# A change to a kernel

A Trainium2 kernel in raw Bass. Each change is traced through the code before it is run; then its result is given, and at the end why.

## The inputs

From the reference program:

~~~python
D_MODEL = 1024
BATCH = 1
SEQ = 128
DEPTH = 2
DEC_BATCH = 1
DEC_SEQ = 512
PAST_LEN = 128
GRID_W = 64
NORM_EPS = 1e-6
D_FF = 4 * D_MODEL
N_EVEN = (DEPTH + 1) // 2
N_ODD = DEPTH // 2
HEAD_DIM = 64
A_HEADS = 8
A_KV_HEADS = 2
A_WIDTH = A_HEADS * HEAD_DIM
A_KV_WIDTH = A_KV_HEADS * HEAD_DIM
Q_BLOCK = 128
ROPE_THETA = 10000.0
ATTN_SCALE = HEAD_DIM ** -0.5
B_HEADS = 8
B_DK = 64
B_DV = 64
B_FDIM = B_HEADS * B_DK
B_VDIM = B_HEADS * B_DV
B_CHUNK = 64
AB_SIZES = (A_WIDTH, A_KV_WIDTH, A_KV_WIDTH, B_FDIM, B_FDIM, B_FDIM, B_VDIM, B_VDIM)
AB_IN = A_WIDTH + 2 * A_KV_WIDTH + 3 * B_FDIM + 2 * B_VDIM
AB_OUT = A_WIDTH + B_VDIM
C_N = 64
C_HEADS = D_MODEL // C_N
DECAY_LORA = 64
AAA_LORA = 64
GATE_LORA = 128
LN_X_EPS = 64e-5
kernel_name = 'hybrid_dit_gqa_hgrn2_rwkv7_step'
~~~

The reference program's inputs, by name, type and shape:

~~~text
x_prompt: float32 [1, 128, 1024]
x_sample: float32 [1, 512, 1024]
cache_attn_k: float32 [1, 1, 128, 2, 64]
cache_attn_v: float32 [1, 1, 128, 2, 64]
state_hgrn_fwd: float32 [1, 1, 8, 64, 64]
state_hgrn_bwd: float32 [1, 1, 8, 64, 64]
state_rwkv_fwd: float32 [1, 1, 16, 64, 64]
state_rwkv_bwd: float32 [1, 1, 16, 64, 64]
c: float32 [1, 1024]
c_ctx: float32 [1024]
ada_w: float32 [2, 1024, 6144]
ada_b: float32 [2, 6144]
norm1_w: float32 [2, 1024]
norm2_w: float32 [2, 1024]
ab_w_in: float32 [1, 1024, 3328]
ab_w_out: float32 [1, 1024, 1024]
attn_q_norm: float32 [1, 64]
attn_k_norm: float32 [1, 64]
hgrn_lb: float32 [2, 512]
hgrn_g_norm: float32 [1, 64]
rwkv_mix: float32 [1, 6, 1024]
rwkv_wr: float32 [1, 1024, 1024]
rwkv_wk: float32 [1, 1024, 1024]
rwkv_wv: float32 [1, 1024, 1024]
rwkv_wo: float32 [1, 1024, 1024]
rwkv_w0: float32 [1, 2, 1024]
rwkv_w1: float32 [1, 2, 1024, 64]
rwkv_w2: float32 [1, 2, 64, 1024]
rwkv_a0: float32 [1, 2, 1024]
rwkv_a1: float32 [1, 2, 1024, 64]
rwkv_a2: float32 [1, 2, 64, 1024]
rwkv_g1: float32 [1, 1024, 128]
rwkv_g2: float32 [1, 128, 1024]
rwkv_k_k: float32 [1, 1024]
rwkv_k_a: float32 [1, 1024]
rwkv_r_k: float32 [1, 16, 64]
rwkv_ln_w: float32 [1, 1024]
rwkv_ln_b: float32 [1, 1024]
mlp_w1: float32 [2, 1024, 4096]
mlp_w2: float32 [2, 4096, 1024]
~~~

## The kernel

This version passes the check below. Parts that the changes do not touch are left out, as marked.

~~~python
from contextlib import ExitStack
import numpy as np
import concourse.bass as bass
from concourse import mybir
F32 = mybir.dt.float32
F32R = mybir.dt.float32r
ALU = mybir.AluOpType
ACT = mybir.ActivationFunctionType
AXX = mybir.AxisListType.X
P = 128
D = 1024
KT = D // P
NS, NP_ = 512, 128
T = NS + NP_
# ... lines 15 to 26 left out
C_ID, C_MEAN, C_BD64, C_ROPE, C_RWKV, C_HGRN, C_SEL, C_DIAG, C_OFF, C_I64, C_SCAN, C_END = (
    0, 128, 256, 384, 512, 768, 1024, 1026, 1282, 1346, 1410, 1410 + T + 1)
def constants():
# ... lines 30 to 32 left out
    c[:, C_MEAN:C_MEAN + P] = 1.0 / D
# ... lines 34 to 56 left out
    both = np.stack([np.cos(ang), np.sin(ang)]).astype(np.float32)
    both = np.repeat(both, 2, axis=2)
    both = np.concatenate([both, both], axis=2)
# ... lines 60 to 63 left out
U_X, U_H = 0, 8
# ... lines 65 to 72 left out
HGROUPS = 4
WB = 2048
HN = T // 2
# ... lines 76 to 78 left out
M_HL = M_HH + 4 * 7 * HN
M_SUM = M_HL + 4 * 8 * HN
# ... lines 81 to 84 left out
def program(nc, a, o):
    with ExitStack() as ctx:
# ... lines 87 to 92 left out
        PC = sb("param_cols", [P, 3, P])
        ADAS = sb("ada", [P, LAYERS, 48, 2])
        SC = sb("silu_c", [P, 2, KT])[:, :, :]
        SCW = sb("silu_c_rows", [P, KT, 32])[:, :, :]
# ... lines 97 to 99 left out
        EPSC = sb("eps_cols", [P, 4])
        NGATE = sb("negative_gate", [P, KT, 2])[:, :, :]
        PS = ctx.enter_context(nc.psum_tensor("psum", [P, 8, 512], F32))
        sems = {}
        def S(name):
            if name not in sems:
                sems[name] = ctx.enter_context(nc.semaphore(name))
            return sems[name]
        def unit(u, n=1):
            return AR[:, u * T:(u + n) * T] if n == 1 else AR[:, u * T:(u + n) * T].rearrange("p (u t) -> p u t", u=n)
        def flat(off, n):
            return AR[:, off:off + n]
        def pair(b, n=T):
            return PS[:, b:b + 2, :].rearrange("p b n -> p (b n)")[:, 0:n]
        def con(c, n=P):
            return CON[:, c:c + n]
        ident = con(C_ID)
        bd64 = con(C_BD64)
        GROUPS = ((0, NS), (NS, NP_))
# ... lines 119 to 123 left out
        def mm(out, lhsT, rhs, start=True, stop=True, shared=False):
            return nc.tensor.matmul(out, lhsT, rhs, start=start, stop=stop, skip_group_check=shared)
# ... lines 126 to 132 left out
        V, A, G = nc.vector, nc.scalar, nc.gpsimd
        def log_exp_tables():
            A.preload_act_table_set("natural_log_exp_and_others")
        def cols(w, c0, n):
            return w[:, c0:c0 + n].rearrange("(k p) n -> p k n", p=P)
# ... lines 138 to 191 left out
        def load_blocks(sp, name, after=lambda i: None, skip=0):
            for i, (w, kt, n, _) in enumerate(stages[name]):
                if i < skip:
                    continue
# ... lines 196 to 206 left out
                after(i)
# ... lines 208 to 217 left out
        def products(pe, name, act, each=None, after=lambda n: None):
            n = first_tile[name]
            for i, (_, kt, cn, tiles) in enumerate(stages[name]):
# ... lines 221 to 223 left out
                for kind, j, _x in tiles:
# ... lines 225 to 227 left out
                    for k in range(kt):
# ... lines 229 to 231 left out
                        if n in fast_of:
# ... lines 233 to 240 left out
                            last = mm(PS[:, pb + 1, 0:NP_], w[:, k, 128 * j:128 * j + 128], act(i, k)[:, NS:T], **se)
                        elif kind == "cm":
                            lw = w[:, k, 128 * j:128 * j + 128]
                            mm(PS[:, pb, 0:NS], lw, act(i, k)[:, 0:NS], **se)
                            last = mm(PS[:, pb + 1, 0:NP_], lw, act(i, k)[:, NS:T], **se)
                        elif kind == "tm":
                            last = mm(PS[:, pb, 0:cn], act(i, k)[:, 128 * _x:128 * _x + 128], w[:, k, :], **se)
                        else:
                            last = mm(PS[:, pb, 0:128], act(i, k)[:, 128 * _x:128 * _x + 128], w[:, k, 128:256], **se)
                    last.then_inc(S("tile_product"), 1)
                    after(n)
# ... lines 252 to 293 left out
                return PROJ_W[q % 2], PROJ_W[2 if q % 2 == 0 else 3 + half],                     lambda k: PROJ_H[half][:, k, 0:NS], lambda k: PROJ_L[half][:, k, 0:NS], x0
            w = OUT_W[int(name[-1])]
            l = int(name[-1])
            return w[q % 2], w[2 + q % 2], lambda k: OUT_H[l][k], lambda k: OUT_L[l][k], x0
        def fast_raw(f):
            n, i, j = fast_n[f]
            name = next(x for x in FAST if first_tile[x] <= n < first_tile[x] + sum(len(b[3]) for b in stages[x]))
            b = first_block[name] + i
            return name, n, b, slot(b, KT, stages[name][i][2])[:, :, 128 * j:128 * j + 128]
        def fast_high(act, f):
            name, n, b, raw = fast_raw(f)
            act.wait_ge(loaded(b), loaded_at[b])
            if f - fast_first[name] >= 2:
                act.wait_ge(S("tile_product"), fast_n[f - 2][0] + 1)
            A.activation(fast_operands(name, n)[0], raw, ACT.Copy).then_inc(S("fast_high"), 1)
        def fast_low(dve, f):
            name, n, _b, raw = fast_raw(f)
            w = fast_operands(name, n)
            dve.wait_ge(S("fast_high"), f + 1)
            V.tensor_tensor(w[1], raw, w[0], ALU.subtract).then_inc(S("fast_low"), 1)
        def tile_at(name, n):
            return next(t for m, _i, t in tile_list(name) if m == n)
        AROW = flat(U_S * T, 1024).rearrange("p (s n) -> p s n", s=2)
        def late(l, b):
            return l == 1 or b >= ADA_FIRST
        LATE = [(0, b) for b in range(ADA_FIRST, 12)] + [(1, b) for b in range(12)]
        AROWS = [AROW, flat((U_S + 12) * T, 1024).rearrange("p (s n) -> p s n", s=2)]
        def ada_bank(l, b):
            return 4 if late(l, b) else 6 + b % 2
        def ada_rows_pe(pe, l, b):
            i = first_block["ada1"] + LATE.index((l, b)) if late(l, b) else first_block["ada0"] + b
            pe.wait_ge(loaded(i), loaded_at[i])
            w = slot(i, 8, 512)
            if late(l, b):
                pe.wait_ge(S("ada_cols"), 12 * l + b)
            elif b >= 2:
                pe.wait_ge(S("ada_cols"), b - 1)
            for k in range(KT):
                st = 32 * (k % 4)
                last = mm(PS[st:st + 32, ada_bank(l, b), :], SCW[:, k, :], w[:, k, :], start=k < 4, stop=k >= 4)
            last.then_inc(S("tile_product"), 1)
        def ada_turn_pe(pe, l, b):
            pe.wait_ge(S("ada_rows"), 12 * l + b + 1)
            for j in range(4):
                ins = nc.tensor.transpose(PS[:, ada_bank(l, b), 128 * j:128 * j + 128],
                                          AROWS[late(l, b)][:, b % 2, 128 * j:128 * j + 128], ident)
            ins.then_inc(S("ada_turned"), 1)
        def ada_act(act, l, b):
            act.wait_ge(S("tile_product"), (first_tile["ada1"] + LATE.index((l, b)) if late(l, b) else first_tile["ada0"] + b) + 1)
            if b >= 2:
                act.wait_ge(S("ada_turned"), 12 * l + b - 1)
            A.activation(AROWS[late(l, b)][:, b % 2, :], PS[:, ada_bank(l, b), :], ACT.Copy).then_inc(S("ada_rows"), 1)
        def ada_cols(dve, l, b):
            dve.wait_ge(S("ada_turned"), 12 * l + b + 1)
            parts = PS[:, ada_bank(l, b), :].rearrange("p (m q x) -> p m x q", m=4, q=4)[:, :, 0:2, :]
            V.tensor_reduce(ADAS[:, l, 4 * b:4 * b + 4, :], parts, AXX, ALU.add).then_inc(S("ada_cols"), 1)
        def ada_pe(pe, l):
            pe.wait_ge(S("silu_rows"), 1)
            for b in range(ADA_FIRST):
                ada_rows_pe(pe, l, b)
                if b == 1:
                    norm_pe(pe, 0)
                if b:
                    ada_turn_pe(pe, l, b - 1)
            ada_turn_pe(pe, l, ADA_FIRST - 1)
        def ada_dve(dve, step, l, b0, b1):
            ADA = ADAS[:, l, :, :]
            dve.wait_ge(S("ada_cols"), 12 * l + b1)
            m = slice(4 * b0, 4 * b1)
            bias = PC[:, 0, R_ADAB + 48 * l + 4 * b0:R_ADAB + 48 * l + 4 * b1]
            for g in range(2):
                step(V.tensor_tensor(ADA[:, m, g], ADA[:, m, g], bias, ALU.add))
            for w, (row, q) in enumerate(((R_N1, 8), (R_N2, 32))):
                if not 4 * b0 <= q < 4 * b1:
                    continue
                for g in range(2):
                    step(V.scalar_tensor_tensor(GAIN[:, 2 * l + w, :, g], ADA[:, q:q + 8, g], 1.0,
                                                PC[:, 0, row + 8 * l:row + 8 * l + 8], ALU.add, ALU.mult))
# ... lines 372 to 382 stand in the diff
                pool.wait_ge(S("norm_square"), 8 * i + k + 1)
                if k > 1:
                    pool.wait_ge(S("norm_squares_added"), 6 * i + k - 1)
                G.tensor_tensor(total, a0 if k == 1 else total, (a0, a1)[k % 2], ALU.add).then_inc(S("norm_squares_added"), 1)
        def norm_rms(act, step, i):
            log_exp_tables()
            act.wait_ge(S("norm_sum"), i + 1)
            r = unit(U_S + 2)
            step(A.activation(r, pair(4), ACT.Ln, bias=EPSC[:, 0:1]))
            A.activation(r, r, ACT.Exp, scale=-0.5).then_inc(S("norm_rms"), 1)
        def norm_act(act, step, i, w):
            H = unit(U_H, 8)
            sh = 0 if w == 0 else 24
            for k in range(KT):
                act.wait_ge(S("norm_scaled"), 8 * i + k + 1)
                if w == 1 and k >= 2:
                    act.wait_ge(S("norm_split"), 8 * (i // 2) + k - 1)
                for g, (t0, n) in enumerate(GROUPS):
                    dst = (NTMP[:, k % 2, :] if w else H[:, k, :])[:, t0:t0 + n]
                    ins = A.activation(dst, unit(U_S + 3 + k % 2)[:, t0:t0 + n], ACT.Identity,
                                       scale=GAIN[:, i, k, g:g + 1], bias=ADAS[:, i // 2, sh + k, g:g + 1])
                ins.then_inc(S("norm_out"), 1)
                if i == 2 and k:
                    scale_act(act, 0, k - 1)
        def norm_pe(pe, i):
            pe.wait_ge(S("norm_squares_added"), 6 * i + 6)
            for x, last in ((unit(NORM_AT[i][2]), False), (unit(NORM_AT[i][1]), True)):
                if last:
                    pe.wait_ge(S("norm_square"), 8 * i + 8)
                mm(PS[:, 4, 0:NS], con(C_MEAN), x[:, 0:NS], start=not last, stop=last)
                ins = mm(PS[:, 5, 0:NP_], con(C_MEAN), x[:, NS:T], start=not last, stop=last)
            ins.then_inc(S("norm_sum"), 1)
        def norm_scale(dve, i, which):
            X = unit(U_X, 8)
            for k in which:
                dve.wait_ge(S("norm_rms"), i + 1)
                if k >= 2:
                    dve.wait_ge(S("norm_out"), 8 * i + k - 1)
                V.tensor_tensor(unit(U_S + 3 + k % 2), X[:, k, :], unit(U_S + 2), ALU.mult).then_inc(S("norm_scaled"), 1)
        def norm_dve(dve, i):
            if i == 0:
                norm_scale(dve, i, range(2, KT))
                return
# ... lines 426 to 436 stand in the diff
            if i == 1 and k == 0:
                for q in range(2):
                    dve.wait_ge(S(f"hgrn_final_out{q}"), 2 * 32)
            split(dve, "norm_high", "norm_split", NTMP[:, k % 2, :], NH[:, k, :], NL[:, k, :])
        NH = in_arena("norm_high", M_NH, [P, KT, T], F32R)[:, :, :]
        NL = in_arena("norm_low", M_NL, [P, KT, T], F32R)[:, :, :]
        NTMP = in_arena("norm_whole", M_HH, [P, 2, T])[:, :, :]
        HBH = in_arena("hidden_high", M_HH, [P, 4, 7, HN], F32R)[:, :, :, :]
        HRAW = in_arena("hidden", M_HL, [P, 4, 8, HN])[:, :, :, :]
        HBL = in_arena("hidden_low", M_HL, [P, 4, 8, HN], F32R)[:, :, :, :]
        WRAW = in_arena("weights", M_RAW, [P, 2, WB])[:, :, :]
        WHI = in_arena("weights_high", M_WH, [P, 2, WB], F32R)[:, :, :]
        WLO = in_arena("weights_low", M_WL, [P, 2, WB], F32R)[:, :, :]
        SUMS = in_arena("weight_sums", M_SUM, [P, 4, 4, P])[:, :, :, :]
        W0H, W0L = (in_arena(f"first_{x}", M_W0 + 1024 * q, [P, KT, P], F32R)[:, :, :] for q, x in enumerate(("high", "low")))
        def block_of(w, kt):
            return w.rearrange("p (k n) -> p k n", k=kt)
        BLOCKS = [(grp, kind, b) for grp in range(HGROUPS) for kind in ("up", "down") for b in range(4)]
        NBLK = len(BLOCKS)
        UPS, TILES = 4 * HGROUPS, 8 * HGROUPS
        FIRST_STEPS = [(0, 0), (0, 1)] + [s for k in range(KT - 2) for s in ((1, k), (0, k + 2))] + [(1, KT - 2), (1, KT - 1)]
        split_n = {}
        H_B11, H_B12, H_B21, H_B22, H_T1, H_T3, H_T2, H_T4 = range(8)
        W_A11, W_S1, W_S2, W_A12, W_S3, W_S4, W_A22 = range(7)
        S_OF = {W_S3: 0, W_S1: 1, W_S2: 2, W_S4: 3}
        R_OF = {W_A11: 0, W_A12: 2, W_A22: 3}
        Q_OF = {1: (W_A11, H_B11), 5: (W_S1, H_T1), 6: (W_S2, H_T2), 2: (W_A12, H_B21), 7: (W_S3, H_T3), 3: (W_S4, H_B22), 4: (W_A22, H_T4)}
        WALK = [(0, q, 0, 3) for q in (1, 5, 2, 3)] + [(0, q, 3, 4) for q in (1, 2)]
        WALK += [(0, 6, 0, 4), (0, 5, 3, 4), (0, 3, 3, 4), (0, 7, 0, 4), (1, 1, 0, 4), (0, 4, 0, 4)]
        for i in (1, 2):
            WALK += [(i, q, 0, 4) for q in (5, 6, 2, 7, 3)] + [(i + 1, 1, 0, 4), (i, 4, 0, 4)]
        WALK += [(3, q, 0, 4) for q in (5, 6, 2, 7, 3, 4)]
        DONE = [(i, q) for i, q, _k0, k1 in WALK if k1 == 4]
        PREPARED = [(0, j) for j in range(7)] + [(i + 1, Q_OF[q][0]) for i, q in DONE if i < 3]
        SUMS_DONE = [max(n for n, (i, j) in enumerate(PREPARED) if i == d and j in S_OF) + 1 for d in range(4)]
        def group_n(l, grp):
            return HGROUPS * l + grp
        def done_n(l, grp, i, q):
            return 28 * group_n(l, grp) + DONE.index((i, q)) + 1
        def prepared_n(l, grp, i, j):
            return 28 * group_n(l, grp) + PREPARED.index((i, j)) + 1
        def bank_of(i, q):
            if i == 0 and q == 3:
                return 3
            return 4 * (i % 2) + {1: 0, 6: 0, 7: 0, 4: 0, 5: 1, 3: 1, 2: 2}[q]
        def tiles_of(x, g):
            return x[:, g % 2, :].rearrange("p (j k n) -> p j k n", j=2, k=KT)
        def slots_of(x):
            return x.rearrange("p s (j k n) -> p (s j) k n", j=4, k=4)
        def quarters(g):
            return WRAW[:, g % 2, :].rearrange("p (k r n) -> p r k n", k=4, r=4)
        def split(dve, high_sem, low_sem, x, high, low):
            split_n[high_sem] = split_n.get(high_sem, 0) + 1
            V.tensor_copy(high, x).then_inc(S(high_sem), 1)
            dve.wait_ge(S(high_sem), split_n[high_sem])
            V.tensor_tensor(low, x, high, ALU.subtract).then_inc(S(low_sem), 1)
        def mlp_sp(sp, l):
            for n, (grp, kind, b) in enumerate(BLOCKS):
                g = NBLK * l + n
                if n >= 2:
                    before, what, i = BLOCKS[n - 2]
                    if what == "up":
                        sp.wait_ge(S("mlp_weights_low"), UPS * l + 4 * before + i + 1)
                    else:
                        sp.wait_ge(S("slot_low"), 28 * group_n(l, before) + max(x for x, (d, _j) in enumerate(PREPARED) if d == i) + 1)
                if kind == "up":
                    c = 1024 * grp + 256 * b
                    src = a["mlp_w1"][l][:, c:c + 256]
                else:
                    src = a["mlp_w2"][l][1024 * grp:1024 * grp + 1024, 256 * b:256 * b + 256]
                sp.dma_start(WRAW[:, g % 2, :].rearrange("p (k n) -> p k n", k=KT), src.rearrange("(k p) n -> p k n", p=P))\
                    .then_inc(S(f"mlp_loaded{g % 2}"), 16)
        def wait_loaded(eng, g):
            eng.wait_ge(S(f"mlp_loaded{g % 2}"), 16 * (g // 2 + 1))
        def mlp_pe(pe, l):
            def up(grp, b):
                g = NBLK * l + 8 * grp + b
                wh, wl = (tiles_of(x, g) for x in (WHI, WLO))
                if grp == 0 and b == 0:
                    pe.wait_ge(S("first_low"), l + 1)
                    for j, k in FIRST_STEPS:
                        if j == 0:
                            pe.wait_ge(S("norm_split"), KT * l + k + 1)
# ... lines 520 to 522 left out
                        for term, (w, x) in enumerate(((high, NH), (high, NL), (low, NH))):
                            for g2 in range(2):
                                ins = mm(PS[:, 2 * j + g2, 0:HN], w, x[:, k, HN * g2:HN * g2 + HN],
# ... lines 526 to 530 left out
                for j in range(2):
# ... lines 532 to 534 left out
                    else:
                        pe.wait_ge(S("down_evacuated"), done_n(l, grp - 1, 2, 4))
                    for k in range(KT):
                        for term, (w, x) in enumerate(((wh, NH), (wh, NL), (wl, NH))):
                            for g2 in range(2):
                                ins = mm(PS[:, 2 * j + g2, 0:HN], w[:, j, k, :], x[:, k, HN * g2:HN * g2 + HN],
                                         start=k == 0 and term == 0, stop=k == KT - 1 and term == 2)
                    ins.then_inc(S("up_product"), 1)
            def down(grp):
                h = 16 * group_n(l, grp)
                for i, q, k0, k1 in WALK:
                    slot_, o = Q_OF[q]
                    bank = bank_of(i, q)
                    if k0 == 0:
                        pe.wait_ge(S("slot_low"), prepared_n(l, grp, i, slot_))
                        if q in (6, 7, 4):
                            pe.wait_ge(S("down_evacuated"), done_n(l, grp, i, {6: 1, 7: 6, 4: 7}[q]))
                        elif q == 3 and i:
                            pe.wait_ge(S("down_evacuated"), done_n(l, grp, i, 5))
                        elif i == 0:
                            pe.wait_ge(S("up_evacuated"), TILES * l + 8 * grp + (7 if q in (1, 5) else 8))
                        elif i >= 2:
                            pe.wait_ge(S("down_evacuated"), done_n(l, grp, i - 2, 4))
                        elif group_n(l, grp):
                            pe.wait_ge(S("down_evacuated"), 28 * group_n(l, grp))
                    if i == 0:
                        last = {H_B11: 1, H_B21: 2, H_B22: 2, H_T1: 3, H_T3: 3, H_T2: 4, H_T4: 4}[o]
                        pe.wait_ge(S("hidden_split"), h + 12 + (last if k1 == 4 else 0))
                    wh, wl = (slots_of(x)[:, slot_] for x in (WHI, WLO))
                    for k in range(k0, k1):
                        xh, xl = HBH[:, k, o - (o > H_B12), :], HBL[:, k, o, :]
                        for term, (w, x) in enumerate(((wh, xh), (wh, xl), (wl, xh))):
                            ins = mm(PS[:, bank, 0:HN], w[:, k, :], x, start=k == 0 and term == 0 and (q in (1, 5, 2) or bank == 3),
# ... lines 568 to 570 left out
            for grp in range(HGROUPS):
# ... lines 572 to 576 left out
        def up_high(act, l, grp, b):
# ... lines 578 to 581 left out
            elif grp:
                act.wait_ge(S("down_product"), done_n(l, grp - 1, 3, (2, 4)[b]))
# ... lines 584 to 594 left out
        def slot_high(act, l, grp, i, j):
            wait_loaded(act, NBLK * l + 8 * grp + 4 + i)
            if i:
                q = next(q for q, (x, _o) in Q_OF.items() if x == j)
                act.wait_ge(S("down_product"), done_n(l, grp, i - 1, q))
            else:
                act.wait_ge(S("up_product"), TILES * l + 8 * grp + (6 if j < 4 else 7 if j < 6 else 8))
            if j in S_OF:
                act.wait_ge(S("weight_sums"), 3 * (4 * group_n(l, grp) + i) + {W_S3: 1, W_S1: 1, W_S2: 2, W_S4: 3}[j])
            A.activation(slots_of(WHI)[:, j], slot_raw(l, grp, i, j), ACT.Copy).then_inc(S("slot_high"), 1)
        def slot_low(dve, l, grp, i, j):
            dve.wait_ge(S("slot_high"), prepared_n(l, grp, i, j))
            V.tensor_tensor(slots_of(WLO)[:, j], slot_raw(l, grp, i, j), slots_of(WHI)[:, j], ALU.subtract)\
                .then_inc(S("slot_low"), 1)
        def weight_sums(dve, l, grp, i, part):
            g, n = NBLK * l + 8 * grp + 4 + i, 3 * (4 * group_n(l, grp) + i)
            w = quarters(g)
            if part == 0:
                wait_loaded(dve, g)
                if n:
                    dve.wait_ge(S("slot_low"), 28 * group_n(l, grp - (i == 0)) + SUMS_DONE[i - 1])
                V.tensor_tensor(SUMS[:, 0:2], w[:, 0:4:3], w[:, 1:2].broadcast_to([P, 2, 4, P]), ALU.add)\
                    .then_inc(S("weight_sums"), 1)
            else:
                dve.wait_ge(S("weight_sums"), n + part)
                V.tensor_tensor(SUMS[:, 1 + part], SUMS[:, part], w[:, (0, 2)[part - 1]], ALU.add).then_inc(S("weight_sums"), 1)
        def mlp_first_block(dve, l):
            g = NBLK * l
            wait_loaded(dve, g)
            raw = block_of(WRAW[:, g % 2, :], KT)[:, :, 0:P]
            V.tensor_copy(W0H, raw).then_inc(S("first_high"), 1)
            dve.wait_ge(S("first_high"), l + 1)
            V.tensor_tensor(W0L, raw, W0H, ALU.subtract).then_inc(S("first_low"), 1)
        def second_tile_high(act, l):
            g = NBLK * l
            raw, high = raw_tiles(g)[:, :, 1, :], tiles_of(WHI, g)[:, 1]
            A.activation(high, raw, ACT.Copy).then_inc(S("mlp_weights_high"), 1)
        def second_tile_low(dve, l):
            g = NBLK * l
            raw, high, low = raw_tiles(g)[:, :, 1, :], tiles_of(WHI, g)[:, 1], tiles_of(WLO, g)[:, 1]
            dve.wait_ge(S("mlp_weights_high"), UPS * l + 1)
            V.tensor_tensor(low, raw, high, ALU.subtract).then_inc(S("mlp_weights_low"), 1)
        def mlp_act(act, step, l):
            def hidden(grp, b, j):
                t = 8 * grp + 2 * b + j
                act.wait_ge(S("up_product"), TILES * l + t + 1)
                h = HRAW[:, b, 2 * j:2 * j + 2, :]
                A.activation(h, PS[:, 2 * j:2 * j + 2, 0:HN], ACT.Relu).then_inc(S("up_evacuated"), 1)
                act.wait_ge(S("up_evacuated"), TILES * l + t + 1)
                A.activation(h, h, ACT.Square).then_inc(S("hidden_raw"), 1)
                act.wait_ge(S("hidden_raw"), TILES * l + t + 1)
                if j == 0:
                    A.activation(HBH[:, b, 0, :], HRAW[:, b, H_B11, :], ACT.Copy).then_inc(S("hidden_high"), 1)
                else:
                    A.activation(HBH[:, b, 1:3, :], HRAW[:, b, H_B21:H_B22 + 1, :], ACT.Copy).then_inc(S("hidden_high"), 1)
            def sums_high(grp, b, part):
                act.wait_ge(S("hidden_sums"), 2 * (4 * group_n(l, grp) + b) + part + 1)
                A.activation(HBH[:, b, 3 + 2 * part:5 + 2 * part, :], HRAW[:, b, 4 + 2 * part:6 + 2 * part, :], ACT.Copy)\
                    .then_inc(S("hidden_high"), 1)
            for grp in range(HGROUPS):
                for b in range(4):
                    if b < 3:
                        up_high(act, l, grp, b + 1)
                    else:
                        for j in range(4):
                            slot_high(act, l, grp, 0, j)
                    hidden(grp, b, 0)
                    if b == 3:
                        slot_high(act, l, grp, 0, W_S3)
                        slot_high(act, l, grp, 0, W_S4)
                    hidden(grp, b, 1)
                    for part in range(2):
                        sums_high(grp, b, part)
                slot_high(act, l, grp, 0, W_A22)
                for i, q in DONE:
                    if i < 3:
                        slot_high(act, l, grp, i + 1, Q_OF[q][0])
                    elif q == 2 and grp + 1 < HGROUPS:
                        up_high(act, l, grp + 1, 0)
                    if l == 0 and grp + 1 == HGROUPS and i and q == 5:
# ... lines 675 to 682 stand in the diff
            V.tensor_scalar(NGATE, ADAS[:, l, 40:48, :], -1.0, None, ALU.mult).then_inc(S("negative_gate"), 1)
            dve.wait_ge(S("negative_gate"), l + 1)
            def hidden(grp, b):
                h, n = HRAW[:, b], 4 * group_n(l, grp) + b
                dve.wait_ge(S("hidden_raw"), TILES * l + 8 * grp + 2 * b + 2)
                V.tensor_tensor(h[:, H_T1:H_T3 + 1, :], h[:, H_B11:H_B22 + 1:3, :], h[:, H_B12:H_B12 + 1, :].broadcast_to([P, 2, HN]), ALU.subtract)\
                    .then_inc(S("hidden_sums"), 1)
                dve.wait_ge(S("hidden_sums"), 2 * n + 1)
                dve.wait_ge(S("hidden_high"), 4 * n + 1)
                V.tensor_tensor(HBL[:, b, H_B11, :], h[:, H_B11, :], HBH[:, b, 0, :], ALU.subtract).then_inc(S("hidden_split"), 1)
                step(V.scalar_tensor_tensor(h[:, H_T2, :], h[:, H_T1, :], -1.0, h[:, H_B22, :], ALU.mult, ALU.subtract))
                V.scalar_tensor_tensor(h[:, H_T4, :], h[:, H_T2, :], -1.0, h[:, H_B21, :], ALU.mult, ALU.subtract).then_inc(S("hidden_sums"), 1)
                dve.wait_ge(S("hidden_sums"), 2 * n + 2)
                dve.wait_ge(S("hidden_high"), 4 * n + 2)
                V.tensor_tensor(HBL[:, b, H_B21:H_B22 + 1, :], h[:, H_B21:H_B22 + 1, :], HBH[:, b, 1:3, :], ALU.subtract).then_inc(S("hidden_split"), 1)
                for part in range(2):
                    if b == 3 and part:
                        evacuate(grp, 0, 1)
                    dve.wait_ge(S("hidden_high"), 4 * n + 3 + part)
                    o = slice(4 + 2 * part, 6 + 2 * part)
                    V.tensor_tensor(HBL[:, b, o, :], h[:, o, :], HBH[:, b, 3 + 2 * part:5 + 2 * part, :], ALU.subtract).then_inc(S("hidden_split"), 1)
            def add(i, row, half, bank):
                m = 2 * i + row
                gate = NGATE if row else ADAS[:, l, 40:48, :]
                for g, t0, t1 in ((0, 0, HN),) if half == 0 else ((0, HN, NS), (1, NS, T)):
                    x, c = X[:, m, t0:t1], t0 - HN * half
                    ins = V.scalar_tensor_tensor(x, PS[:, bank, c:c + t1 - t0], gate[:, m, g:g + 1], x, ALU.mult, ALU.add)
                return ins
            def evacuate(grp, i, q):
                n = done_n(l, grp, i, q)
                dve.wait_ge(S("down_product"), n)
                if n > 1:
                    dve.wait_ge(S("down_evacuated"), n - 1)
                bank = bank_of(i, q)
                if i == 0 and q == 5:
                    add(i, 0, 1, bank)
                row, half = {1: (0, 0), 2: (0, 0), 6: (0, 1), 3: (0, 1), 5: (1, 1), 7: (1, 1), 4: (1, 0)}[q]
                add(i, row, half, bank).then_inc(S("down_evacuated"), 1)
            for grp in range(HGROUPS):
                for b in range(4):
                    if b < 3:
                        up_low(dve, l, grp, b + 1)
                    else:
                        for part in range(3):
                            weight_sums(dve, l, grp, 0, part)
                        for j in range(6):
                            slot_low(dve, l, grp, 0, j)
                    hidden(grp, b)
                for i, q in DONE:
                    if (i, q) != (0, 1):
                        evacuate(grp, i, q)
                    else:
                        slot_low(dve, l, grp, 0, W_A22)
                    if i < 3:
                        if q == 1:
                            weight_sums(dve, l, grp, i + 1, 0)
                        elif q in (5, 2) and DONE.index((i, q)) == 7 * i + 1:
                            weight_sums(dve, l, grp, i + 1, 1)
                            weight_sums(dve, l, grp, i + 1, 2)
                        slot_low(dve, l, grp, i + 1, Q_OF[q][0])
                    elif q == 7 and grp + 1 < HGROUPS:
                        up_low(dve, l, grp + 1, 0)
        def in_dve(dve, step):
            H = unit(U_H, 8)
            for k in range(KT):
                dve.wait_ge(S("norm_out"), k + 1)
                step(V.tensor_copy(IN_T[:, k % 2, :], H[:, k, 0:NS]))
                V.tensor_tensor(IN_L[:, k, :], H[:, k, 0:NS], IN_T[:, k % 2, :], ALU.subtract).then_inc(S("in_split"), 1)
            f0 = fast_first["in"]
            fast_low(dve, f0)
            dve.wait_ge(S("in_split"), KT)
            dve.wait_ge(S("tile_product"), fast_n[f0][0])
            for k in range(KT):
                V.tensor_copy(IN_H[:, k, 0:NS], H[:, k, 0:NS]).then_inc(S("fast_x"), 1)
            n0 = first_tile["in"]
            fast_low(dve, f0 + 1)
            for n in range(n0 + 11, n0 + 31):
                i, x = n - n0, tile_at("in", n)[2]
                if i < 30:
# ... lines 762 to 770 left out
                elif i >= 23:
                    dve.wait_ge(S("gate_sigmoid"), i - 22)
                    V.tensor_tensor(unit(x), pair(2 * (n % 2)), unit(U_S + n % 2), ALU.mult).then_inc(S("tile_evacuated"), 1)
        def out_x(name, k):
            return unit((U_MIX if name == "out0" else U_R) + k)[:, 0:NS]
        def residual_dve(dve, name, gate):
            ADA = ADAS[:, int(name[-1]), :, :]
            X = unit(U_X, 8)
# ... lines 779 to 795 left out
        def out_splits_act(act, step, name):
# ... lines 797 to 802 left out
            for k in range(KT):
                if k < 6:
                    fast_high(act, f0 + 2 + k)
                norm_square(act, i, k, "tile_evacuated", first_tile[name] + k + 1)
            norm_rms(act, step, i)
        def evac_act(act, name, func, tm_dst, after=lambda n: None, gated=lambda x: False):
            first_gated = first_tile["in"] + 23
            for n, i, (kind, j, x) in tile_list(name):
                act.wait_ge(S("tile_product"), n + 1)
                pb = 2 * (n % 2)
                if gated(x) and kind == "cm":
                    if n - first_gated >= 2:
                        act.wait_ge(S("tile_evacuated"), n - 1)
                    A.activation(unit(U_S + n % 2), pair(pb), ACT.Sigmoid).then_inc(S("gate_sigmoid"), 1)
                    if n + 2 in fast_of and fast_raw(fast_of[n + 2])[0] == name:
                        fast_high(act, fast_of[n + 2])
                    continue
                if kind == "cm":
                    ins = A.activation(unit(x), pair(pb), func(x))
# ... lines 822 to 827 left out
                after(n)
# ... lines 829 to 838 left out
        def qk_act(act, step, n):
            i = n - first_tile["in"]
            if 10 <= i < 15:
# ... lines 842 to 845 left out
                A.activation(unit(U_S + k % 2), unit(U_Q + QK_TILES[k]), ACT.Square).then_inc(S("qk_square"), 1)
            if i == 11:
                log_exp_tables()
            if 11 <= i < 16:
# ... lines 850 to 854 left out
                step(A.activation(r, pair(4), ACT.Ln, bias=EPSC[:, 0:1]))
# ... lines 856 to 868 left out
        def qk_pe(pe, n):
            i = n - first_tile["in"]
            if 11 <= i < 16:
# ... lines 872 to 877 left out
                mm(PS[:, 5, 0:NP_], bd64, sq[:, NS:T]).then_inc(S("qk_sum"), 1)
            if 13 <= i < 18:
# ... lines 880 to 883 left out
                mm(PS[:, 6, 0:NS], con(C_ROPE), unit(U_Q + QK_TILES[k])[:, 0:NS]).then_inc(S("qk_swapped"), 1)
# ... lines 885 to 908 left out
        HALF = [slice(0, 64), slice(64, 128)]
# ... lines 910 to 913 left out
        def attn_pe(pe):
            def scores(m):
# ... lines 916 to 918 left out
                for c0, n, b in ((0, NS, 0), (NS, NP_, 1)) if t < 4 else ((T, NP_, 0),):
                    for h, r in enumerate(HALF):
                        ins = mm(PS[:, 2 * h + b, 0:n], unit(U_Q + hp)[r, 128 * t:128 * t + 128], KD[r, hp // 2, c0:c0 + n])
# ... lines 922 to 954 left out
        def attn_dve(dve, step):
            def row_max(m):
                k = keys_of(ATT[m][1])
                dve.wait_ge(S("att_scores"), m + 1)
                for h in range(2):
                    st = att_small(m, h)
                    step(V.tensor_reduce(st[:, 0:1], pair(2 * h, k), AXX, ALU.max))
# ... lines 962 to 982 left out
        def attn_act(act):
            def exps(m):
# ... lines 985 to 987 left out
                for h in range(2):
                    st = att_small(m, h)
                    act.wait_ge(S("att_max"), 2 * m + h + 1)
                    A.activation(PR[m % 2][:, h, 0:k], pair(2 * h, k), ACT.Exp, scale=ATTN_SCALE, bias=st[:, 1:2],
# ... lines 992 to 1033 left out
        def hgrn_pe(pe):
# ... lines 1035 to 1092 left out
            def norm(p):
# ... lines 1094 to 1096 left out
                mm(PS[:, 7, 0:NP_], bd64, ON[:, 1, NS:T]).then_inc(S("hgrn_o_sum"), 1)
# ... lines 1098 to 1121 left out
        def hgrn_dve(dve, step):
# ... lines 1123 to 1143 left out
            def mask(m):
# ... lines 1145 to 1147 left out
                for d in range(2):
                    ins = V.tensor_tensor(HGM[:, m % 2, d, :, :], PS[:, 0:2, 128 * d:128 * d + 128],
                                          con(C_HGRN + 128 * d).unsqueeze(1).broadcast_to([P, 2, 128]), ALU.mult)
                ins.then_inc(S("hgrn_masked"), 1)
            def states(m):
# ... lines 1153 to 1160 left out
                for x in range(2):
                    if 2 * i + x == 7:
                        continue
# ... lines 1164 to 1208 left out
        def hgrn_act(act, step):
            act.wait_ge(S("kv_stored"), 32)
            def logs(p):
                if p:
                    act.wait_ge(S("hgrn_staged"), 2 * p)
                for d in range(2):
                    A.activation(HT[:, d, :], h_key(p, d), ACT.Ln).then_inc(S("hgrn_log"), 1)
# ... lines 1216 to 1233 left out
            def square(p):
                act.wait_ge(S("hgrn_o"), p + 1)
                A.activation(ON[:, 1, :], ON[:, 0, :], ACT.Square).then_inc(S("hgrn_o_square"), 1)
            def rms(p):
                act.wait_ge(S("hgrn_o_sum"), p + 1)
                step(A.activation(ON[:, 1, :], pair(6), ACT.Ln, bias=EPSC[:, 0:1]))
# ... lines 1240 to 1428 left out
        def run_iteration(n, order, tasks, side=None, aux={}):
            for entry in order:
# ... lines 1431 to 1433 left out
                if not first <= m < NB:
                    continue
# ... lines 1436 to 1462 left out
        def rwkv_pe(pe):
            before = [None]
            def wide(lhsT, rhs):
                mm(PS[:, 6, 0:NS], lhsT, rhs[:, 0:NS])
                return mm(PS[:, 7, 0:NP_], lhsT, rhs[:, NS:T])
# ... lines 1468 to 1472 left out
            def lora(w, c0, t0, n):
                for d, r in enumerate(HALF):
                    for h in range(2):
                        ins = mm(PS[HALF[h], 6 + d, c0:c0 + n], LW[r, w, 64 * h:64 * h + 64], MID[r, w, t0:t0 + n])
                return ins
            def side(item):
# ... lines 1479 to 1482 left out
                if kind in LORA:
                    pe.wait_ge(S("rwkv_weights"), 64 * (q + 1))
                    if kind == "prompt":
                        lora(0, 0, NS, NP_)
                        lora(1, NP_, NS, NP_).then_inc(S("rwkv_lora"), 1)
# ... lines 1488 to 1515 left out
                elif kind == "values":
                    for t in range(TT_):
                        ins = nc.tensor.transpose(pair(6)[:, 128 * t:128 * t + 128], RV[:, t, 128 * q:128 * q + 128], ident)
                    ins.then_inc(S("rwkv_values_psum"), 1)
            def to_token(bank, c0, lhsT, rhs):
                for hh, d, h in ALL8:
                    ins = mm(PS[HALF[d], bank + h, c0 + 64 * hh:c0 + 64 * hh + 64], lhsT[HALF[h], d, hh, :], rhs[HALF[h], d, hh, :])
                return ins
            def to_home(bank, c0, lhsT, rhs):
                for hh, d, h in ALL8:
                    ins = mm(PS[HALF[h], bank + d, c0 + 64 * hh:c0 + 64 * hh + 64], lhsT[HALF[d], h, hh, :], rhs[HALF[d], h, hh, :])
                return ins
            def on_token(bank, lhsT, rhs):
                for hh, h, d in ALL8:
                    c0 = 128 * h + 64 * hh
                    ins = mm(PS[HALF[d], bank, c0:c0 + 64], lhsT[HALF[d], h, hh, :], rhs[HALF[d], h, hh, :])
                return ins
            def from_keys(m, c0, lhsT, rhs):
                for hh, d, h, c in units_of(m):
                    ins = mm(PS[HALF[d], h, c0 + 64 * hh:c0 + 64 * hh + 64], lhsT(d, c, HALF[h]), rhs(d, c, HALF[h]))
# ... lines 1536 to 1577 left out
            def off_diagonal(m):
# ... lines 1579 to 1581 left out
                for hh, h, d in ALL8:
                    c0 = 128 * h + 64 * hh
                    last = mm(PS[HALF[d], 2, c0:c0 + 64], QO[m % 2][HALF[d], h, 0, hh, :], DD[HALF[d], h, 1, hh, :])
                    c0 = 128 * step_of(d, hh) + 64 * h
                    ins = mm(PS[HALF[d], 3, c0:c0 + 64], KB[m % 2][HALF[1 - d], h, d, hh, 0:64], UV[m % 2][HALF[1 - d], step_of(d, hh), 2 * d + h, :])
                last.then_inc(S("b_product"), 1)
# ... lines 1588 to 1652 left out
        def rwkv_act(act, step):
# ... lines 1654 to 1658 left out
            def side(item):
                kind, q = item
                if kind in LORA:
# ... lines 1662 to 1666 left out
                    for w in range(2) if kind == "prompt" else ("wa".index(kind),):
                        for d in range(2):
                            col = (R_W0, R_A0)[w] + 8 * d + q
                            bias = PC[:, 1, col:col + 1]
                            if kind == "prompt":
                                ins = A.activation((SW, AD)[w][d][:, NS:T], PS[:, 6 + d, NP_ * w:NP_ * w + NP_], ACT.Sigmoid, bias=bias)
                            else:
                                ins = A.activation((SW, AD)[w][d][:, 0:NS], PS[:, 6 + d, :], ACT.Sigmoid, bias=bias)
                    ins.then_inc(S("rwkv_sig"), 1)
                elif kind == "k_sum":
                    log_exp()
                    act.wait_ge(S("rwkv_k_max"), q + 1)
                    step(A.activation(RT, RT, ACT.Ln, scale=64.0 * LN_LIFT))
                    A.activation(RT, RT, ACT.Exp, scale=-0.5, bias=EPSC[:, 2:3]).then_inc(S("rwkv_k_rs"), 1)
# ... lines 1681 to 1690 left out
                elif kind == "mean":
                    act.wait_ge(S("rwkv_centred"), q + 1)
                    A.activation(SQ2, K[:, q, :], ACT.Square).then_inc(S("rwkv_yc_square"), 1)
                elif kind == "bonus":
                    act.wait_ge(S("rwkv_bonus_psum"), q + 1)
                    A.activation(BN[q % 2], pair(6), ACT.Copy, scale=64.0).then_inc(S("rwkv_bonus"), 1)
                elif kind == "var":
                    log_exp()
                    act.wait_ge(S("rwkv_var"), q + 1)
                    step(A.activation(RT2, pair(6), ACT.Ln, bias=EPSC[:, 1:2]))
                    A.activation(RT2, RT2, ACT.Exp, scale=-0.5).then_inc(S("rwkv_y_rs"), 1)
            def k_square(q):
                if q:
                    act.wait_ge(S("rwkv_staged"), 5 * q)
                A.activation(SQ, K[:, q, :], ACT.Square, scale=PC[:, 1, R_KK + q:R_KK + q + 1]).then_inc(S("rwkv_k_square"), 1)
# ... lines 1706 to 1764 left out
        def rwkv_dve(dve, step):
            i64 = con(C_I64, 64).unsqueeze(1).unsqueeze(1).broadcast_to([P, 2, 2, 64])
# ... lines 1767 to 1775 left out
            def k_max(q):
                dve.wait_ge(S("rwkv_k_sum"), q + 1)
                V.tensor_scalar(RT, pair(6), 1e-24 / 64, None, ALU.max).then_inc(S("rwkv_k_max"), 1)
# ... lines 1779 to 1802 left out
            def pairs_of(bank, c0, n):
                return PS[:, bank:bank + 2, c0:c0 + 2 * n].rearrange("p d (h x) -> p d h x", h=2)
            both = CON[:, C_RWKV:C_RWKV + 256].rearrange("p (d x) -> p d x", d=2)
            off = con(C_OFF, 64).unsqueeze(1).unsqueeze(1).broadcast_to([P, 2, 2, 64])
            def gram(m):
                dve.wait_ge(S("a_product"), 4 * m + A_PR["Q"])
                V.tensor_tensor(QD.rearrange("p d w h x -> p d (w h x)"), PS[:, 0:2, 0:256],
                                con(C_DIAG, 256).unsqueeze(1).broadcast_to([P, 2, 256]), ALU.mult).then_inc(S("a_vector"), 1)
# ... lines 1811 to 1846 left out
            def side(item):
# ... lines 1848 to 1850 left out
                elif kind == "mean":
                    dve.wait_ge(S("rwkv_mean"), q + 1)
                    V.tensor_tensor(K[:, q, :], YS, pair(6), ALU.subtract).then_inc(S("rwkv_centred"), 1)
                elif kind == "gate":
                    dve.wait_ge(S("rwkv_gate"), q + 1)
                    V.tensor_tensor(R[:, q, :], K[:, q, :], pair(6), ALU.mult).then_inc(S("rwkv_pair_done"), 1)
                elif kind == "values":
                    dve.wait_ge(S("rwkv_bonus"), q + 1)
                    dve.wait_ge(S("rwkv_values_psum"), q + 1)
                    V.tensor_tensor(BN[q % 2], BN[q % 2], pair(6), ALU.mult).then_inc(S("rwkv_bonus_v"), 1)
# ... lines 1861 to 1898 left out
        def rwkv_pool(pool, step):
            def units(x):
                return con(C_I64, 64)[x].unsqueeze(1).broadcast_to([x.stop - x.start, 2, 64])
            i64 = con(C_I64, 64).unsqueeze(1).unsqueeze(1).broadcast_to([P, 2, 2, 64])
# ... lines 1903 to 1921 left out
            def plus_one(m, sem, count, out, x):
                G.tensor_tensor(out, x, i64, ALU.add).then_inc(S(sem), 1)
                pool.wait_ge(S(sem), count)
# ... lines 1925 to 1980 left out
        def load_input(sp):
            sp.dma_start(con(0, C_END), a["constants"]).then_inc(S("const_loaded"), 16)
# ... lines 1983 to 2005 left out
        def setup_pe(pe):
            def turn(k):
# ... lines 2008 to 2010 left out
                for t in range(TT_):
                    ins = nc.tensor.transpose(pair(b)[:, 128 * t:128 * t + 128], XROWS[:, t, 128 * k:128 * k + 128], ident)
# ... lines 2013 to 2023 left out
        def setup_act(act, step):
            for k in range(KT):
# ... lines 2026 to 2033 left out
                A.activation(unit(U_X + k), pair(2 * (k % 2)), ACT.Copy).then_inc(S("x_in"), 1)
                if k:
                    norm_square(act, 0, k - 1, "x_in", k)
            norm_square(act, 0, KT - 1, "x_in", KT)
        def setup_dve(dve, step):
            step(V.memset(EPSC[:, 0:1], EPS))
            step(V.memset(EPSC[:, 1:2], LN_X_EPS))
            step(V.memset(EPSC[:, 2:3], LN_LIFT_BACK))
# ... lines 2042 to 2058 left out
        def out_pe(pe):
            for t in range(TT_):
                for b in range(2):
# ... lines 2062 to 2064 left out
                    for k in range(4):
                        ins = nc.tensor.transpose(PS[:, b, 128 * k:128 * k + 128],
                                                  unit(U_X + 4 * b + k)[:, 128 * t:128 * t + 128], ident)
# ... lines 2068 to 2110 left out
        def _(pe):
# ... lines 2112 to 2114 left out
            products(pe, "in", act_h, each=lambda i, k: pe.wait_ge(S("norm_out"), k + 1), after=lambda n: qk_pe(pe, n))
# ... lines 2116 to 2138 left out
        def _(dve):
# ... lines 2140 to 2143 left out
            norm_scale(dve, 0, range(2))
# ... lines 2145 to 2254 left out
~~~

## The check

Each version is built for the chip and then run in the instruction-level simulator with its race detector on. The run must end, and the outputs must be finite and agree with the reference within bounds. A version can fail by a data race, a semaphore race, a deadlock, NaN or inf, wrong values, a read of memory that it has not written, or a refusal by the build. The simulator fills memory that was never written with NaN and refuses most reads of bytes that still belong to an earlier tile. The race detector takes semaphore waits and drains, with what follows from them, as order. Queue order serves between TensorE's matmuls and transposes, except in the row-tile case below; on another engine it does not order a compute instruction's write after an earlier compute instruction's read, whatever the distance. It also counts as data races, when nothing orders them, two engines on one PSUM bank and 32-partition quadrant, reads included; two matmuls from different row tiles of one tiling mode into one bank and quadrant; and two Pool instructions in which different Q7 cores both read or both write the same 16 partitions, the cores being counted from each operand's start partition. A wait on an engine's compute instruction covers its earlier compute instructions. Most reads of SBUF or PSUM bytes last written under another tensor's name are refused, padding included.

## Change 1, to the kernel above

~~~diff
--- before.py
+++ after.py
@@ -372,11 +372,17 @@
             V.memset(SML[:, 20:21], 0.0).then_inc(S("tile_evacuated"), b1 - b0)
         norms = [0]
         NORM_AT = [(24, 25, 26), (U_S, U_S + 1, U_S + 5), (16, 17, 18), (U_S, U_S + 1, U_S + 5)]
-        def norm_square(act, i, k, ready, count):
+        def norm_square(act, i, k, ready, count, first_half=None):
             act.wait_ge(S(ready), count)
             if k >= 2:
                 act.wait_ge(S("norm_squares_added"), 6 * i + max(1, k - 2))
-            A.activation(unit(NORM_AT[i][k % 2]), unit(U_X + k), ACT.Square).then_inc(S("norm_square"), 1)
+            to, x = unit(NORM_AT[i][k % 2]), unit(U_X + k)
+            if first_half:
+                c0, after = first_half
+                A.activation(to[:, c0:T], x[:, c0:T], ACT.Square)
+                act.wait_ge(S(ready), after)
+                to, x = to[:, 0:c0], x[:, 0:c0]
+            A.activation(to, x, ACT.Square).then_inc(S("norm_square"), 1)
         def norm_pool(pool, i):
             a0, a1, total = (unit(u) for u in NORM_AT[i])
             for k in range(1, KT - 1):
@@ -426,11 +432,12 @@
             norm_scale(dve, i, range(2))
             for k in range(KT):
                 if i == 2:
+                    norm_scale(dve, i, range(k + 2, min(k + 3, KT)))
                     mix_dve(dve, None, 0, k)
-                else:
-                    norm_split(dve, i, k)
-                    if k == 0:
-                        second_tile_low(dve, i // 2)
+                    continue
+                norm_split(dve, i, k)
+                if k == 0:
+                    second_tile_low(dve, i // 2)
                 norm_scale(dve, i, range(k + 2, min(k + 3, KT)))
         def norm_split(dve, i, k):
             dve.wait_ge(S("norm_out"), 8 * i + k + 1)
@@ -675,8 +682,9 @@
                         for k in (2 * i - 2, 2 * i - 1):
                             norm_square(act, 2, k, "down_evacuated", done_n(l, grp, i - 1, 4))
             if l == 0:
-                for k in (KT - 2, KT - 1):
-                    norm_square(act, 2, k, "down_evacuated", 28 * HGROUPS)
+                last = HGROUPS - 1
+                norm_square(act, 2, KT - 2, "down_evacuated", done_n(l, last, 3, 3))
+                norm_square(act, 2, KT - 1, "down_evacuated", done_n(l, last, 3, 7), (HN, done_n(l, last, 3, 4)))
                 norm_rms(act, step, 2)
         def mlp_dve(dve, step, l):
             X = unit(U_X, 8)
~~~

### Trace

1. The hunks in order.
- Hunk 1: `norm_square` gains `first_half=None`. When given, it squares columns c0..T without an increment, waits again on `ready`, then squares 0..c0 with the `norm_square` increment. Buffers: `unit(NORM_AT[i][k % 2])`, `unit(U_X + k)`.
- Hunk 2: in `norm_dve` with i == 2, `norm_scale(k+2)` now precedes `mix_dve(k)`. Other i keep their order.
- Hunk 3: the last two squares of norm 2 wait for `done_n(0, 3, 3, 3)` and `done_n(0, 3, 3, 7)`, then `done_n(0, 3, 3, 4)`, in place of `28 * HGROUPS` = 112.

2. Counts. `DONE` holds the WALK entries with k1 == 4: (0,1) (0,2) (0,6) (0,5) (0,3) (0,7) (1,1) (0,4), then (1,5) (1,6) (1,2) (1,7) (1,3) (2,1) (1,4), then (2,5) (2,6) (2,2) (2,7) (2,3) (3,1) (2,4), then (3,5) (3,6) (3,2) (3,7) (3,3) (3,4). That is 28 entries, indices 0 to 27. With `group_n(0, 3)` = 3, (3,7) is 84+26 = 110, (3,3) is 111, (3,4) is 112. Each `evacuate` waits for n-1, so the count covers a prefix.

3. Does the k = 6 square read a finished X[6]? For i = 3, row 0 is m = 6. Its writers are q = 1, 2 (half 0) and q = 6, 3 (half 1). The last is (3,3), count 111, and the wait is 111. X[6] is complete.

4. Does the k = 7 square read a finished X[7]? Row 1 is m = 7. Half 1, columns 320..639, is written by q = 5 and 7, the last at 110. Half 0, columns 0..319, is written by q = 4 at 112. HN = 640//2 = 320, and `c0` = HN matches `((0, HN, NS), (1, NS, T))`. The first activation reads 320..639 after 110; the second reads 0..319 after 112. The evacuation at 112 writes only 0..319, disjoint from the first read. This closes.

5. Square buffers. NORM_AT[2] = (16, 17, 18). k = 6 writes unit 16 after `norm_squares_added` >= 12+4 = 16, which is the pool's k = 4 read of a0. k = 7 writes unit 17 after 12+5 = 17, the pool's k = 5 read of a1. That wait precedes both halves. The first half has no increment, but a wait on the second, later on the same engine, covers it. Units 16 and 17 were already being written by squares 0 to 5 during the MLP, so no new space is touched.

6. Who depends on the old wait for 112 through the k = 6 square? The pool adds k = 6 after `pool.wait_ge(S("norm_square"), 8 * i + k + 1)` = 23, the increment of square 6. It then raises `norm_squares_added` to 18. Formerly this implied `down_evacuated` >= 112; now it implies only 111. Square 7 is not in that chain.

7. The consumer of 18 is `norm_pe(pe, 2)`: `pe.wait_ge(S("norm_squares_added"), 6 * i + 6)` = 18. Its first trip has `last` False, so it does not wait for `norm_square` 24. It issues `mm(PS[:, 4, 0:NS], con(C_MEAN), ..., start=True)` and the same into bank 5. The wait for 24 comes only on the second trip.

8. Which banks are still to be evacuated at 111? `bank_of(3, 4)` = 4 * (3 % 2) + 0 = 4. Evacuation 112 is `V.scalar_tensor_tensor(x, PS[:, 4, 0:320], ...)`, a VectorE read of bank 4 over all quadrants. The first norm matmul writes bank 4, columns 0..511, all quadrants. Bank 5 belongs to q = 5 and 3, both evacuated by 111, so it is safe; bank 4 is not.

9. Does another wait order them? On PE, product (3,4) increments `down_product` to 112. Its own waits need evacuation (3,7), count 110, because of `{6: 1, 7: 6, 4: 7}[q]`. After it no printed wait on PE asks for `down_evacuated` 112 before norm 2. The PE queue orders the matmuls among themselves only, not against the VectorE read. On DVE, evacuation 112 waits for `down_product` 112, after (3,3) at 111. From 111 two paths run in parallel: ACT square 6, Pool add 6, PE matmul into bank 4; and DVE evacuation 112 out of bank 4. Nothing shown joins them. The PE block's lines around the `norm_pe(pe, 2)` call are left out, so a wait there cannot be excluded.

10. Consequence. The Trainium skill's PSUM page says a TensorE write and a VectorE read on one bank and quadrant at once raise `PSUM_COLLISION`, and that such accesses need a semaphore guard by bank. Besides the collision, the norm matmul may overwrite the (3,4) product before it is read. In time the square and pool add may take longer than the evacuation, but this check takes semaphores as order, not durations.

11. Hunk 2, deadlock. For i == 2, trip k = 0: scale 2 waits for `norm_out` 17, from ACT k = 0. Trip 1: scale 3 waits for 18, which ACT raises at k = 1 before `scale_act(0)`. Trip 2: scale 4 waits for 19, after `scale_act(0)`, whose possible need of mix 0 is already met on DVE. Last trips k = 6, 7: `range(8, 8)` and `range(9, 8)` are empty. The scale buffer U_S+3+k%2 is freed by the `norm_out` wait. The body of `mix_dve` is left out.

12. Other callers: the setup and out-projection `norm_square` calls pass no `first_half` and keep their behaviour. For i = 1 and 3 the order of `norm_split`, `second_tile_low` and `norm_scale` is unchanged.

13. Weighing. Half-row reads and square buffers close on printed lines; the reordered scale rests also on the left-out bodies of `mix_dve` and `scale_act`. The shortened wait on square 6 removes the only printed guard between evacuation (3,4) out of bank 4 and the first mean matmul into bank 4. The forecast is a data race reported there, unless an unseen PE wait covers it. Wrong values would be only a secondary effect.

Verdict before the run: it fails with a data race (chance of passing: 8 in 100).

### Result

The version failed with a data race.

~~~text
PsumBankConflict: PSUM bank conflict (core 0): PE WRITE(psum) and the earlier DVE READ(psum) both use PSUM bank 4, partitions 0-31, and nothing orders them: the earlier instruction is DVE instruction #1020 and engine PE is only synchronized with DVE instructions through #1019.
Prior Instruction I-22189 : DVE TensorScalarPtr wait:S[down_evacuated]>=111 out=[dt.float32@arena_49_set+4480:[[49792, 128], [1, 320]]] in=[dt.float32@psum_set+2048:[[4096, 128], [1, 320]], dt.float32@negative_gate_set+14:[[16, 128], [1, 1]], dt.float32@arena_49_set+4480:[[49792, 128], [1, 320]]] op0=AluOpType.mult reverse0=False op1=AluOpType.add reverse1=False apply_transpose=False is_tensor_scalar_addr=False is_scalar_tensor_tensor=True is_tensor_tensor_scan=False negate_second_output=False  update:S[down_evacuated]++1
Current Instruction I-6591 :  PE Matmult wait:S[norm_squares_added]>=18 out=[dt.float32@psum_set+2048:[[4096, 128], [1, 512]]] in=[dt.float32@arena_49_set+11520:[[49792, 128], [1, 512]], dt.float32@constants_set+128:[[2052, 128], [1, 128]]] start_tensor_calc=True stop_tensor_calc=False tile_size=(128, 128) tile_position=(0, 0) 
~~~

## Trying a fix

Steps 6 to 9 already found this fault: the DVE read with `down_evacuated` >= 111 is evacuation (3,4), raising 112, and the PE write with `norm_squares_added` >= 18 is the first mean matmul. Offset 2048 is bank 4. The repair gives PE the count 112 before that matmul.

~~~diff
--- before.py
+++ after.py
@@ -412,4 +412,6 @@
                     scale_act(act, 0, k - 1)
         def norm_pe(pe, i):
+            if i == 2:
+                pe.wait_ge(S("down_evacuated"), 28 * HGROUPS)
             pe.wait_ge(S("norm_squares_added"), 6 * i + 6)
             for x, last in ((unit(NORM_AT[i][2]), False), (unit(NORM_AT[i][1]), True)):
~~~

The new wait orders both banks' mean matmuls after evacuation 112, and the earlier squares and half-row square keep their shorter waits. It cannot close a cycle: evacuation 112 needs only `down_product` 112, issued earlier on PE, and evacuation 111. Layer 1's increments should come after norm 2, so the count is exact. The remaining risk is a second fault in the reordered `mix_dve` trips, whose body is left out, or in a left-out PE line that relied on the old chain. Chance of passing: 88 in 100.

The patched version passed the check.

The run shows that in this check count 112 on PE before the first mean matmul is enough; the patched version was not run on a chip. The patch cures the fault. It gives up overlapping the first mean pass with evacuation (3,4), though bank 5 did not need that wait. Sums in banks 2 and 3, last evacuated at 102 and 89, with `norm_rms` reading them there, might keep that overlap. The printed lines do not show every later use of those banks. No hunk was tested alone.

## Why change 1 failed

The deciding rule is that two engines may not use one PSUM bank and quadrant without an order between them; it is in the check's rules and on the Trainium skill's PSUM page. Before the change, the 112 that square 6 waited for protected the bank. By that page a chip would raise `PSUM_COLLISION` and could return wrong data if the two overlap; the matmul could also overwrite the unread product.

The trace in hindsight. The trace's forecast was right, and steps 6 to 9 decided it. The recount gives the counts of step 2.

Step 9 left open a wait in the omitted PE lines; the message shows that none covered this pair. Step 11 left `mix_dve` unread; the patched version keeps the reordered scale, so in this check it does no harm. The half-row squares of steps 4 and 5 also stay in the patched version.

To carry over. When a wait on an evacuation count is loosened because the data it reads is ready earlier, follow its increment through every engine to the PSUM accesses that it releases. Check that no evacuation which the lower count leaves outstanding uses the same bank and quadrant from another engine, unless another wait orders the two.
